# A change to a kernel

A Trainium2 kernel in raw Bass. Each change is traced through the code before it is run; then its result is given, and at the end why.

## The inputs

From the reference program:

~~~python
D_MODEL = 1024
BATCH = 1
SEQ = 1024
DEPTH = 2
CHUNK = 64
N_META = 16
N_A_LAYERS = DEPTH // 2
N_B_LAYERS = DEPTH - N_A_LAYERS
GDN_HEADS = 8
GDN_HEAD_DIM = 128
GDN_WIDTH = GDN_HEADS * GDN_HEAD_DIM
CONV_WIDTH = 4
SB_HEADS = 16
SB_HEAD_DIM = 64
SB_WIDTH = SB_HEADS * SB_HEAD_DIM
SB_BLOCK = 128
D_FF = -(-(8 * D_MODEL) // (3 * 256)) * 256
GDN_IN_COLS = 4 * GDN_WIDTH + 2 * GDN_HEADS
EPS = 1e-6
kernel_name = "yoco_gdn_stickbreaking_hybrid"
_drawn_inputs = setup_inputs
def setup_inputs(seed: int = 0) -> dict:
    key = jax.random.key(seed)
    ks = jax.random.split(key, 20)
    f32 = jnp.float32
    dense = lambda k, shape, fan_in: jax.random.normal(k, shape, f32) * (fan_in ** -0.5)
    gain = lambda k, shape: 1.0 + 0.02 * jax.random.normal(k, shape, f32)
    dt = jnp.exp(jax.random.uniform(ks[5], (N_A_LAYERS, GDN_HEADS), f32, math.log(1e-3), math.log(1e-1)))
    return {
        "x": jax.random.normal(ks[0], (BATCH, SEQ, D_MODEL), f32),
        "meta_tokens": jax.random.normal(ks[1], (N_META, D_MODEL), f32),
        "gdn_norm_g": gain(ks[2], (N_A_LAYERS, D_MODEL)),
        "gdn_w_in": dense(ks[3], (N_A_LAYERS, D_MODEL, GDN_IN_COLS), D_MODEL),
        "gdn_conv_w": dense(ks[4], (N_A_LAYERS, CONV_WIDTH, 3 * GDN_WIDTH), CONV_WIDTH),
        "gdn_a_log": jnp.log(jax.random.uniform(ks[6], (N_A_LAYERS, GDN_HEADS), f32, 1.0, 16.0)),
        "gdn_dt_bias": dt + jnp.log(-jnp.expm1(-dt)),
        "gdn_onorm_g": gain(ks[7], (N_A_LAYERS, GDN_HEAD_DIM)),
        "gdn_w_out": dense(ks[8], (N_A_LAYERS, GDN_WIDTH, D_MODEL), GDN_WIDTH),
        "kv_norm_g": gain(ks[9], (D_MODEL,)),
        "w_kv": dense(ks[10], (D_MODEL, 2 * SB_WIDTH), D_MODEL),
        "sb_norm_g": gain(ks[11], (N_B_LAYERS, D_MODEL)),
        "sb_w_q": dense(ks[12], (N_B_LAYERS, D_MODEL, SB_WIDTH), D_MODEL),
        "sb_w_o": dense(ks[13], (N_B_LAYERS, SB_WIDTH, D_MODEL), SB_WIDTH),
        "ffn_norm_g": gain(ks[14], (DEPTH, D_MODEL)),
        "ffn_w_gate_up": dense(ks[15], (DEPTH, D_MODEL, 2 * D_FF), D_MODEL),
        "ffn_w_down": dense(ks[16], (DEPTH, D_FF, D_MODEL), D_FF),
        "final_norm_g": gain(ks[17], (D_MODEL,)),
    }
def setup_inputs(seed=0):
    import zlib
    import numpy as np
    out = dict(_drawn_inputs(seed))
    spreads = {}
    factors = {'gdn_onorm_g': 4.438,
     'kv_norm_g': 5.395,
     'sb_norm_g': 8.0,
     'ffn_norm_g': 3.021,
     'final_norm_g': 2.872}
    for name, (base, spread) in spreads.items():
        noise = np.random.default_rng([zlib.crc32(name.encode()), seed]).standard_normal(out[name].shape)
        drawn = base * np.exp(spread * noise) if base else spread * noise
        out[name] = __import__('jax').numpy.asarray(drawn.astype(out[name].dtype))
    for name, factor in factors.items():
        out[name] = (out[name] * factor).astype(out[name].dtype)
    return out
~~~

## The kernel

This version passes the check below. Parts that the changes do not touch are left out, as marked.

~~~python
import concourse.bass as bass
from concourse import mybir
from contextlib import ExitStack
F32 = mybir.dt.float32
F32R = mybir.dt.float32r
BF16 = mybir.dt.bfloat16
ALU = mybir.AluOpType
ACT = mybir.ActivationFunctionType
D = 1024
KT = D // 128
SEQ = 1024
META = 16
L = SEQ + META
GH, GD = 8, 128
FF = 2816
EPS = 1e-6
C = 104
# ... lines 18 to 26 left out
ALL_CH = [(0, 348), (348, 346), (694, 346)]
SEQ_CH = [(META, 512), (META + 512, 512)]
SEQ_NCH = [(META + 256 * i, 256) for i in range(4)]
FG = FF // 256
# ... lines 31 to 39 left out
P_IN = Phase(32, 4, ALL_CH, None)
P_GO = Phase(8, 4, ALL_CH, P_IN)
P_F0 = Phase(6 * FG, 6, ALL_CH, P_GO, 4 * FG)
P_KV = Phase(16, 4, ALL_CH, P_F0)
P_Q = Phase(8, 4, SEQ_CH, P_KV)
P_O = Phase(8, 4, SEQ_CH, P_Q)
# ... lines 46 to 83 left out
def trunk(nc, x, meta_tokens, gdn_norm_g, gdn_w_in, gdn_conv_w, gdn_a_log, gdn_dt_bias, gdn_onorm_g,
# ... lines 85 to 92 left out
    w_in = gdn_w_in[0].rearrange("(k p) n -> p k n", p=128)
# ... lines 94 to 100 left out
    with ctx:
        def sem(name):
            return ctx.enter_context(nc.semaphore(name))
        def keep(name, shape, dt=F32):
            return ctx.enter_context(nc.sbuf_tensor(name, shape, dt))
        hT = keep("hT", [128, KT, L])
        ident = keep("ident", [128, 128])
        ones = keep("ones", [128, 128])
        identb = keep("identb", [128, 128], BF16)
        maskb = keep("maskb", [128, 128], BF16)
        pvec = keep("pvec", [128, 121 + 24])
        epsc = keep("epsc", [128, 4])
        CONV, GN, ON, KVN, SBN, FN, FIN = 0, 96, 104, 105, 113, 121, 137
        with ExitStack() as a:
            def over_x(name, shape, dt=F32):
                return a.enter_context(nc.sbuf_tensor(name, shape, dt))
            with ExitStack() as b:
# ... lines 118 to 131 stand in the diff
                gts = b.enter_context(nc.sbuf_tensor("gts", [C, NC, 8], F32))
                gT = b.enter_context(nc.sbuf_tensor("gT", [8 * NC, C], F32))
            with ExitStack() as b:
                raw45 = [b.enter_context(nc.sbuf_tensor(f"raw{s}", [128, D], F32)) for s in (4, 5)]
            WL45 = [over_x(f"WL{s}", [128, D], F32R) for s in (4, 5)]
            WH45 = [over_x(f"WH{s}", [128, D], F32R) for s in (4, 5)]
            gact = over_x("gact", [128, L])
            aact = over_x("aact", [128, L])
            AH = over_x("AH", [128, 2, L], F32R)
            AL = over_x("AL", [128, 2, L], F32R)
# ... lines 142 to 147 left out
        with ExitStack() as a:
            def att_x(name, shape, dt=F32):
                return a.enter_context(nc.sbuf_tensor(name, shape, dt))
# ... lines 151 to 166 left out
        with ExitStack() as a:
            def head_only(name, shape):
                return a.enter_context(nc.sbuf_tensor(name, shape, F32))
# ... lines 170 to 178 left out
        XL = keep("XL", [128, KT, L], F32R)
        with ExitStack() as a:
            rs = a.enter_context(nc.sbuf_tensor("rs", [128, L], F32))
            sqa = a.enter_context(nc.sbuf_tensor("sqa", [128, L], F32))
            sqt = a.enter_context(nc.sbuf_tensor("sqt", [128, 512], F32))
        with ExitStack() as a:
            def gdn_const(name, shape, dt=F32):
                return a.enter_context(nc.sbuf_tensor(name, shape, dt))
            tri = gdn_const("tri", [C, C])
            negm = gdn_const("negm", [C, C])
# ... lines 189 to 197 stand in the diff
            def key_query(tag):
                with ExitStack() as b:
                    kr = [b.enter_context(nc.sbuf_tensor(f"kraw{tag}{i}", [128, L], F32)) for i in range(2)]
                return (kr, [att(f"KL{tag}{i}", [128, L], F32R) for i in range(2)],
                        [att(f"KH{tag}{i}", [128, L], F32R) for i in range(2)],
# ... lines 203 to 219 left out
        with ExitStack() as a:
            def core(name, shape, dt=F32):
                return a.enter_context(nc.sbuf_tensor(name, shape, dt))
# ... lines 223 to 254 left out
        WH = [keep(f"WH{s}", [128, D], F32R) for s in range(4)] + WH45
        YH = keep("YH", [128, KT, L], F32R)
        YL = keep("YL", [128, KT, L], F32R)
        PS = ctx.enter_context(nc.psum_tensor("PS", [128, 8, 512], F32))
        raw_in = [sem(f"raw_in{s}") for s in range(6)]
        w_gain, w_hi, w_lo, mm_chunk, taken, d_mm, d_add = (sem(n) for n in (
            "w_gain", "w_hi", "w_lo", "mm_chunk", "taken", "d_mm", "d_add"))
        y_hi, y_lo, sq_r, acc_r, ss_r, ssln, r_r = (sem(n) for n in (
            "y_hi", "y_lo", "sq_r", "acc_r", "ss_r", "ssln", "r_r"))
        c_dt = sem("c_dt")
# ... lines 265 to 270 stand in the diff
        ob = sem("ob")
        stored = [sem("stored0"), sem("stored1")]
        gate_r, silu_g, gate_2, act_a, act_h, act_l = (sem(n) for n in (
# ... lines 274 to 283 stand in the diff
                  "sq m0 lt qk sm2").split():
            cs[n] = [sem(f"c_{n}{g}") for g in range(2)]
        c_load, c_loadv, c_gb, c_gs, c_gate, c_s0, x_hi, x_lo = (sem(n) for n in (
            "c_load", "c_loadv", "c_gb", "c_gs", "c_gate", "c_s0", "x_hi", "x_lo"))
        def by_head(t):
            return t.rearrange("p (h j) -> p h j", h=HG)
        t_load = [sem("t_load0"), sem("t_load1")]
        (t_vload, t_hi, t_lo, t_dv, t_zero, t_z, t_kp, t_p, t_tr, t_ca, t_pv, t_ot, t_oh, t_ol) = (
            sem(f"t_{n}") for n in "vload hi lo dv zero z kp p tr ca pv ot oh ol".split())
# ... lines 293 to 295 left out
        qraw, bias = [qraw0, qraw1], [bias0, bias1]
# ... lines 297 to 308 left out
        def weights_of(ph, j):
            w = {P_GO: w_go, P_KV: w_kvv, P_Q: w_q, P_O: w_o}[ph]
            return w[:, :, ds(j * 128, 128)]
        def slot3(t):
            return t[:, :].rearrange("p (k n) -> p k n", k=KT)
        TILES = [(0, META, 8)] + [(META + 128 * t, 128, t) for t in range(8)]
        IN_JOBS = [(h, s) for h in range(GH) for s in range(3)] + [(h, 3) for h in range(GH)]
        QKV = 3 * GH
        GO_ORDER = [(0, 0), (0, 1), (1, 0), (1, 1), (0, 2), (1, 2)] + [(l, ch) for l in range(2, 8) for ch in range(3)]
# ... lines 318 to 348 stand in the diff
                    sp.dma_start(s_g.rearrange("c h j -> (c h) j"), gT[:, :]).then_inc(c_gs, 16)
                if j == 30:
                    for b in range(2):
                        sp.wait_ge(stored[b], 8 * QKV)
# ... lines 353 to 355 left out
                    sp.dma_start(gBc[:, :, :], s_g[0:1].broadcast_to([128, 8, C])).then_inc(c_gb, 16)
            for b in range(2):
                sp.wait_ge(stored[b], 16 * 16)
            sp.wait_ge(mm_chunk, P_GO.mm0)
# ... lines 360 to 364 left out
            for c in range(1, NC):
# ... lines 366 to 368 left out
                sp.dma_start(gBc[:, :, :], s_g[c:c + 1].broadcast_to([128, 8, C])).then_inc(c_gb, 16)
# ... lines 370 to 454 left out
            sp.wait_ge(mm_chunk, P_O.mm0)
# ... lines 456 to 469 left out
            sp.dma_start(gB[:, :], final_norm_g.rearrange("(a n) -> a n", a=1).broadcast_to([128, D])).then_inc(c_dt, 16)
            for t in range(QB):
                sp.wait_ge(x_cpv, 9 + t + 1)
# ... lines 473 to 478 left out
        def _(pool):
            pool.memset(ones[:, :], 1.0).then_inc(cst, 1)
            pool.memset(ident[:, :], 0.0).then_inc(cst, 1)
            pool.memset(negm[:, :], 0.0).then_inc(cst, 1)
            pool.memset(tri[:, :], 1.0).then_inc(cst, 1)
            pool.memset(lvl[:, :, :], 1.0).then_inc(cst, 1)
            pool.memset(maskb[:, :], NEG).then_inc(cst, 1)
# ... lines 486 to 492 stand in the diff
                               pattern=[[-1, 128]], channel_multiplier=1).then_inc(cst2, 1)
            pool.affine_select(out=tri[:, :], in_=tri[:, :], compare_op=ALU.is_ge, fill=0.0, base=0,
                               pattern=[[1, C]], channel_multiplier=-1).then_inc(cst2, 1)
            pool.affine_select(out=negm[:, :], in_=negm[:, :], compare_op=ALU.is_ge, fill=NEG, base=0,
                               pattern=[[1, C]], channel_multiplier=-1).then_inc(cst2, 1)
            pool.affine_select(out=maskb[:, :], in_=maskb[:, :], compare_op=ALU.is_ge, fill=0.0, base=0,
                               pattern=[[1, 128]], channel_multiplier=-1).then_inc(cst2, 1)
            n = 5
            for v in range(LEVELS):
                b = 1 << v
                for col0, cnt, w in level_blocks(b):
                    if w <= b:
                        pool.memset(lvl[:, v, col0:C], 0.0).then_inc(cst2, 1)
# ... lines 506 to 508 left out
                    pool.affine_select(out=view, in_=view, compare_op=ALU.is_ge, fill=0.0, base=-col0,
                                       pattern=[[-2 * b, cnt], [0, w]], channel_multiplier=1).then_inc(cst2, 1)
                    pool.wait_ge(cst2, n + 1)
                    pool.affine_select(out=view, in_=view, compare_op=ALU.is_ge, fill=0.0, base=col0 + b - 1,
                                       pattern=[[2 * b, cnt], [0, w]], channel_multiplier=-1).then_inc(cst2, 1)
                    pool.wait_ge(cst2, n + 2)
                    pool.memset(view[:, :, 0:b], 0.0).then_inc(cst2, 1)
# ... lines 516 to 527 stand in the diff
                    pool.wait_ge(cs["ss"][g], h)
                src = Xqk[:, :, :].rearrange("p (w h) j -> p w h j", w=2)[:, :, HG * g:HG * g + HG, :]
                pool.tensor_tensor(sq[g][:, :, :].rearrange("p w (h j) -> p w h j", h=HG), src, src,
                                   ALU.mult).then_inc(cs["sq"][g], 1)
            for j, (h, s) in enumerate(IN_JOBS):
# ... lines 533 to 538 left out
            pool.wait_ge(mm_chunk, P_GO.mm0)
            for g in range(2):
                pool.memset(S[g][:, :], 0.0).then_inc(c_s0, 1)
            def mask(c, k, g):
# ... lines 543 to 548 left out
                pool.tensor_tensor(by_head(LT[g][:, (k - 1) % LTB, :]), by_head(NT[c % 2][g][:, :]),
                                   lvl[:, k, :].unsqueeze(1).broadcast_to([C, HG, C]), ALU.mult).then_inc(cs["lt"][g], 1)
            def first_mask(h, g):
# ... lines 552 to 554 left out
                pool.tensor_tensor(by_head(U[h % 2][g][:, :]), by_head(NT[h % 2][g][:, :]),
                                   lvl[:, 0, :].unsqueeze(1).broadcast_to([C, HG, C]), ALU.mult).then_inc(cs["m0"][g], 1)
# ... lines 557 to 661 left out
            pool.wait_ge(mm_chunk, P_O.mm0)
# ... lines 663 to 670 left out
            def result(j):
                pool.wait_ge(t_ot, 4 * (j + 1))
                pool.tensor_copy(XH[:, j, META:L], oT[:, :]).then_inc(t_oh, 1)
                pool.wait_ge(t_oh, j + 1)
                pool.tensor_tensor(XL[:, j, META:L], oT[:, :], XH[:, j, META:L].bitcast(F32), ALU.subtract).then_inc(t_ol, 1)
# ... lines 676 to 685 left out
        def _(act):
            def hi(s, count):
                act.wait_ge(raw_in[s], count)
                act.activation(WH[s][:, :], raw[s][:, :], ACT.Copy).then_inc(w_hi, 1)
            def hi_scaled(s, count):
                act.wait_ge(w_gain, count)
                act.activation(WH[s][:, :], raw[s][:, :], ACT.Copy).then_inc(w_hi, 1)
            def rsqrt(dst, sums, i):
                act.wait_ge(ss_r, i + 1)
# ... lines 695 to 720 stand in the diff
                if j < QKV:
                    act.wait_ge(conv, 4 * (j + 1))
                else:
                    act.wait_ge(taken, TAKEN0[P_IN] + 3 * (j + 1))
                if j > 1:
                    act.wait_ge(stored[b], 16 * (j // 2))
                act.activation(obuf[:, b, :], cac[:, :], ACT.Silu).then_inc(ob, 1)
                if j + 4 < len(IN_JOBS):
                    hi_scaled(j % 4, j + 5)
            def norms(h, g):
                act.wait_ge(cs["ss"][g], h + 1)
                if g or h:
                    act.wait_ge(cs["kn"][1 - g], h + g)
                b0 = 4 if g and h else 6
# ... lines 735 to 741 stand in the diff
            act.activation(t80[1][:, :, :], t80[1][:, :, :], ACT.Exp, scale=-1.0).then_inc(sml, 1)
            act.activation(t80[2][:, :, :], ab[:, :, 8:16], ACT.Exp, scale=-1.0).then_inc(sml, 1)
# ... lines 744 to 754 stand in the diff
                    norms(0, j // 2 - 14)
            act.preload_act_table_set(LOG_EXP)
            def decays(h, g):
# ... lines 758 to 762 left out
                act.activation(by_head(EG[g][:, :]), gBc[:, HG * g:HG * g + HG, :], ACT.Exp)
                act.activation(egl[:, h % 3, HG * g:HG * g + HG].unsqueeze(2), gBc[:, HG * g:HG * g + HG, C - 1:C],
                               ACT.Exp).then_inc(cs["eg"][g], 1)
            def masked(h, g):
                act.wait_ge(cs["dm"][g], h + 1)
                act.activation(kdx[g][:, :], kdx[g][:, :], ACT.Exp).then_inc(cs["dec"][g], 1)
                act.activation(dec[g][:, :], dec[g][:, :], ACT.Exp).then_inc(cs["dec"][g], 1)
            def values(h, g):
# ... lines 771 to 773 left out
                act.activation(V[h % 2][g][:, :], PS[0:C, 7, :], ACT.Copy).then_inc(cs["vt"][g], 1)
            def copy_x(c, v, g):
                act.wait_ge(cs["x"][g], 6 * c + v + 1)
                act.activation(Xs[g][:, :], PS[0:C, 2 * g, 0:GW], ACT.Copy).then_inc(cs["xc"][g], 1)
            def copy_t(c, v, g):
                act.wait_ge(cs["ut"][g], 6 * c + v + 2)
                act.activation(T[g][:, :], PS[0:C, 2 * g, 0:GW], ACT.Copy).then_inc(cs["tc"][g], 1)
            def result(t, g):
# ... lines 782 to 785 left out
                act.activation(osq[g][:, :], PS[:, 4 + g + 2 * (t == NC - 1), 0:GW], ACT.Square).then_inc(cs["oc"][g], 1)
                act.activation(o[g][:, :], PS[:, 4 + g + 2 * (t == NC - 1), 0:GW], ACT.Copy).then_inc(cs["oc"][g], 1)
# ... lines 788 to 916 left out
            def split_keys(j, b):
                kr, _, KH, QS = keys_of(j)
# ... lines 919 to 978 left out
            def result(ch):
                act.wait_ge(t_ot, 4 * PAIRS - 2 * ch)
                act.wait_ge(t_lo, 4 * PAIRS)
                act.activation(XH[:, PAIRS - 1, META + 512 * ch:META + 512 * ch + 512], oT[:, 512 * ch:512 * ch + 512],
                               ACT.Copy).then_inc(t_oh, 1)
# ... lines 984 to 989 left out
            for t in range(QB):
                b = OUT_BANK[t]
                act.wait_ge(x_tr, 20 + t + 1)
                if t >= 4:
                    act.wait_ge(o_out[t % 4], 16)
                act.activation(fo[:, t % 4, :], PSf[:, 512 * b:512 * b + D], ACT.Square, accum_out=fsq[:, t:t + 1]).then_inc(sq_r, 1)
                act.wait_ge(sq_r, SQ_END + t + 1)
                act.activation(fsq[:, t:t + 1], fsq[:, t:t + 1], ACT.Ln, bias=epsc[:, 0:1], scale=1.0 / D).then_inc(ssln, 1)
                act.wait_ge(ssln, R_END + t + 1)
                act.activation(fsq[:, t:t + 1], fsq[:, t:t + 1], ACT.Exp, scale=-0.5).then_inc(r_r, 1)
        @block.vector
        def _(dve):
            def lo(s, count):
                dve.wait_ge(w_hi, count)
                dve.tensor_tensor(WL[s][:, :], raw[s][:, :], WH[s][:, :].bitcast(F32), ALU.subtract).then_inc(w_lo, 1)
            def gain(s, col, count):
# ... lines 1006 to 1047 stand in the diff
                if s == 3:
# ... lines 1049 to 1063 stand in the diff
                            y = dve.tensor_scalar(cac[:, :], cin[:, 0:L], w, None, ALU.mult)
                        else:
                            dve.wait_ge(conv, 4 * j + i)
                            y = dve.scalar_tensor_tensor(cac[:, :], cin[:, i:i + L], w, cac[:, :], ALU.mult, ALU.add)
                        y.then_inc(conv, 1)
                if j + 3 < len(IN_JOBS):
                    lo((j + 3) % 4, j + 4)
                if j + 4 < len(IN_JOBS):
                    gain(j % 4, GN, 16 * (j // 4 + 2))
            def unit(h, g):
# ... lines 1074 to 1076 left out
                    dve.wait_ge(cs["tr"][g], h)
                    dve.wait_ge(cs["qk"][g], 2 * h)
                dve.tensor_tensor(KQ[g][:, :, 0, :], Xqk[:, 8 + HG * g:8 + HG * g + HG, :], by_head(rr[:, 1, :]), ALU.mult)
                dve.scalar_tensor_tensor(KQ[g][:, :, 1, :], Xqk[:, HG * g:HG * g + HG, :], GD ** -0.5, by_head(rr[:, 0, :]),
# ... lines 1081 to 1086 stand in the diff
            dve.wait_ge(c_dt, 32)
            dve.wait_ge(ab_cp, 4)
# ... lines 1089 to 1095 stand in the diff
            dve.tensor_tensor(t80[0][:, :, :], t80[0][:, :, :], t80[1][:, :, :], ALU.add).then_inc(sml, 1)
            dve.tensor_scalar(t80[2][:, :, :], t80[2][:, :, :], 1.0, None, ALU.add).then_inc(sml, 1)
            dve.wait_ge(sml, 9)
            dve.scalar_tensor_tensor(gts[:, :, :], t80[0][:, :, :], -1.0, alog[:, :].unsqueeze(1).broadcast_to([C, NC, 8]),
                                     ALU.mult, ALU.mult).then_inc(sml, 1)
# ... lines 1101 to 1107 stand in the diff
            dve.wait_ge(sml, SMALL)
            dve.wait_ge(mm_chunk, P_GO.mm0)
            def differences(h, g):
                dve.wait_ge(c_gb, 16 * (h + 1))
# ... lines 1112 to 1114 left out
                for i in range(HG):
                    dve.scalar_tensor_tensor(dec[g][:, i * C:(i + 1) * C], gBc[0:C, HG * g + i, :],
                                             sm[:, h, HG * g + i:HG * g + i + 1], negm[:, :], ALU.subtract, ALU.add)
                dve.tensor_tensor(kdx[g][:, :].unsqueeze(2), gBc[0:C, HG * g:HG * g + HG, C - 1:C],
                                  sm[:, h, HG * g:HG * g + HG].unsqueeze(2), ALU.subtract).then_inc(cs["dm"][g], 1)
            def scores(h, g):
# ... lines 1121 to 1132 left out
                dve.tensor_tensor(attn[p][g][:, :].rearrange("p (b h j) -> p b h j", b=2, h=2),
                                  PS[0:C, b0:b0 + 2, 0:GW].rearrange("p b (h w j) -> p b h w j", h=2, w=2)[:, :, :, 1, :],
                                  dec[g][:, :].rearrange("p (b h j) -> p b h j", b=2, h=2), ALU.mult).then_inc(cs["att"][g], 1)
            def keys(h, g):
# ... lines 1137 to 1140 left out
                dve.tensor_tensor(by_head(Kd[h % 2][g][:, :]), by_head(PS[0:C, 6, :]),
                                  kdx[g][:, :].unsqueeze(2).broadcast_to([C, HG, 128]), ALU.mult).then_inc(cs["kd"][g], 1)
# ... lines 1143 to 1173 left out
            def low(ch, g):
                t0, n = ALL_CH[ch]
                dve.wait_ge(x_hi, 2 * ch + g + 1)
                dve.tensor_tensor(XL[:, HG * g:HG * g + HG, t0:t0 + n], onx[:, HG * g:HG * g + HG, t0:t0 + n],
                                  XH[:, HG * g:HG * g + HG, t0:t0 + n].bitcast(F32), ALU.subtract).then_inc(x_lo, 1)
# ... lines 1179 to 1228 left out
            def residual(ph, col, yc):
# ... lines 1230 to 1233 left out
                def add(l, ch):
# ... lines 1235 to 1262 left out
            def ffn(ph, layer):
# ... lines 1264 to 1287 left out
                def add(g, u, banks=banks):
# ... lines 1289 to 1379 left out
            def outputs(j, ch):
# ... lines 1381 to 1385 left out
                for w, (q0, q1) in enumerate(((0, 96), (96, 128))):
                    v = bias[j % 2][:, w, 4 * ch:4 * ch + 4].unsqueeze(2).broadcast_to([128, 4, q1 - q0])
                    dve.tensor_tensor(dst[:, :, q0:q1], src[:, :, q0:q1], v, ALU.add).then_inc(t_ot, 1)
# ... lines 1389 to 1395 left out
            for ch in (1, 0):
# ... lines 1397 to 1399 left out
                dve.tensor_tensor(XL[:, PAIRS - 1, cols], oT[:, 512 * ch:512 * ch + 512], XH[:, PAIRS - 1, cols].bitcast(F32),
                                  ALU.subtract).then_inc(t_ol, 1)
# ... lines 1402 to 1406 left out
        def _(pe):
            def chunk(s, bank, t0, n, hi=YH, low=YL, late=None):
                for k in range(KT):
                    if late and k == KT - 1:
                        pe.wait_ge(*late)
                    wh, wl = WH[s][:, 128 * k:128 * k + 128], WL[s][:, 128 * k:128 * k + 128]
                    xh, xl = hi[:, k, t0:t0 + n], low[:, k, t0:t0 + n]
                    pe.matmul(PS[:, bank, 0:n], wl, xh, start=(k == 0), stop=False)
# ... lines 1415 to 1459 stand in the diff
                    pe.wait_ge(taken, TAKEN0[P_IN] + 3 * j + ch - 5)
                    chunk(j % 4, 3 * (j % 2) + ch, t0, n)
            def key_sums(h, g):
                b0 = 4 if g and h else 6
# ... lines 1464 to 1469 left out
                    pe.wait_ge(cs["oc"][1], 2 * h - 2)
                elif g == 1 and h:
                    pe.wait_ge(cs["att"][1], h)
                elif g == 1:
# ... lines 1474 to 1492 stand in the diff
            def hd(t, h, w=C):
                return t[:, h * w:(h + 1) * w]
            def key_products(h, g):
                b0 = 4 if g else 6
# ... lines 1497 to 1718 left out
            def scores(U):
                j, u = divmod(U, NU)
                h, i = UNITS[u]
                _, KL, KH, QS = keys_of(j)
# ... lines 1723 to 1728 left out
                c0 = 0
                while c0 < n:
# ... lines 1731 to 1738 left out
                    c0 = c1
# ... lines 1740 to 1767 left out
            def weigh(U):
# ... lines 1769 to 1771 left out
                bank, c0 = 6 + i // 4, 128 * (i % 4)
# ... lines 1773 to 1871 left out
~~~

## The check

Each version is built for the chip and then run in the instruction-level simulator with its race detector on. The run must end, and the outputs must be finite and agree with the reference within bounds. A version can fail by a data race, a semaphore race, a deadlock, NaN or inf, wrong values, a read of memory that it has not written, or a refusal by the build. The simulator fills memory that was never written with NaN and refuses most reads of bytes that still belong to an earlier tile.

## Change 1, to the kernel above

~~~diff
--- before.py
+++ after.py
@@ -118,14 +118,14 @@
                 xin = b.enter_context(nc.sbuf_tensor("xin", [128, 9, D], F32))
                 prow = b.enter_context(nc.sbuf_tensor("prow", [128, 128], F32))
                 prow2 = b.enter_context(nc.sbuf_tensor("prow2", [24, 128], F32))
-                sqx = b.enter_context(nc.sbuf_tensor("sqx", [128, 2, KT, 128], F32))
+                sqx = b.enter_context(nc.sbuf_tensor("sqx", [128, D], F32))
             with ExitStack() as b:
                 b.enter_context(nc.sbuf_tensor("xpad", [128, KT, L], F32))
                 obuf = b.enter_context(nc.sbuf_tensor("obuf", [128, 2, L], F32))
                 cin = b.enter_context(nc.sbuf_tensor("cin", [128, L + 3], F32))
                 cac = b.enter_context(nc.sbuf_tensor("cac", [128, L], F32))
                 rsA = b.enter_context(nc.sbuf_tensor("rsA", [128, L], F32))
-                abT = b.enter_context(nc.sbuf_tensor("abT", [16, L], F32))
+                abT = b.enter_context(nc.sbuf_tensor("abT", [128, L], F32))
                 alog = b.enter_context(nc.sbuf_tensor("alog", [C, 8], F32))
                 dtb = b.enter_context(nc.sbuf_tensor("dtb", [C, 8], F32))
                 t80 = [b.enter_context(nc.sbuf_tensor(f"t80_{i}", [C, NC, 8], F32)) for i in range(3)]
@@ -189,9 +189,10 @@
             lvl = gdn_const("lvl", [C, LEVELS, C])
             ab = gdn_const("ab", [C, NC, 16])
             sm = gdn_const("sm", [C, NC, 40])
-            wab = gdn_const("wab", [128, KT, 16])
-            wabH = gdn_const("wabH", [128, KT, 16], F32R)
-            wabL = gdn_const("wabL", [128, KT, 16], F32R)
+            wab = gdn_const("wab", [128, KT, 32])
+            rcol = gdn_const("rcol", [128, 16])
+            rdiag = gdn_const("rdiag", [128, 2, 128])
+            pick = gdn_const("pick", [128, 16])
         with ExitStack() as a:
             def att(name, shape, dt=F32):
                 return a.enter_context(nc.sbuf_tensor(name, shape, dt))
@@ -265,6 +266,7 @@
         x_in = [sem(f"x_in{i}") for i in range(3)]
         p_in, cst, cst2, x_tr, x_cpa, x_cpv, p_cp = (sem(n) for n in (
             "p_in", "cst", "cst2", "x_tr", "x_cpa", "x_cpv", "p_cp"))
+        y_lp, x_ss, x_rc, x_dg, x_rb, x_r = (sem(n) for n in ("y_lp", "x_ss", "x_rc", "x_dg", "x_rb", "x_r"))
         ab_in, ab_h, ab_l, ab_mm, ab_cp, sml = (sem(n) for n in (
             "ab_in", "ab_h", "ab_l", "ab_mm", "ab_cp", "sml"))
         conv = sem("conv")
@@ -274,10 +276,10 @@
             "gate_r", "silu_g", "gate_2", "act_a", "act_h", "act_l"))
         o_out = [sem(f"o_out{i}") for i in range(4)]
         block = ctx.enter_context(nc.Block())
-        SQ0 = {"x": 0, P_GO: 9, P_F0: 33, P_O: 36}
+        SQ0 = {P_GO: 0, P_F0: 24, P_O: 27}
         ACC0 = {P_GO: 0, P_F0: 21, P_O: 30}
-        R0 = {"x": 0, P_GO: 9, P_F0: 12, P_O: 15}
-        SQ_END, R_END = 52, 17
+        R0 = {P_GO: 0, P_F0: 3, P_O: 6}
+        SQ_END, R_END = 43, 8
         Y0 = {"x": 0, P_GO: 9, P_F0: 19, P_O: 22}
         cs = {}
         for n in ("ss kk tr x xu ut ks up op sp oss rn eg dec vt xc tc oc orn dm kn nt att u1 u kd r us snew on "
@@ -318,31 +320,28 @@
         PLACE = {P_GO: {lc: i for i, lc in enumerate(GO_ORDER)},
                  P_O: {(l, ch): 2 * l + ch for l in range(8) for ch in range(2)}}
         X_GROUP = [0, 0, 0, 0, 1, 1, 1, 2, 2]
+        ON_POOL = (2, 4, 6, 8)
+        OPENED = {(0, 0): 1, (1, 0): 2, (0, 1): 3, (1, 1): 4, (0, 2): 5, (1, 2): 6}
+        Y_NEED = [(3, 1), (4, 3), (5, 4)]
         @block.sync
         def _(sp):
             def in_weight(j):
                 h, s = IN_JOBS[j]
                 sp.dma_start(slot3(raw[j % 4]), w_in[:, :, h * 128 + s * D:h * 128 + s * D + 128]).then_inc(raw_in[j % 4], 16)
-            sp.dma_start(prow[0:96, :], gdn_conv_w[0].rearrange("w (t p) -> (w t) p", p=128)).then_inc(p_in, 16)
-            for col, v in ((GN, gdn_norm_g[0]), (KVN, kv_norm_g), (SBN, sb_norm_g[0])):
-                sp.dma_start(prow[col:col + 8, :], v.rearrange("(t p) -> t p", p=128)).then_inc(p_in, 16)
-            sp.dma_start(prow[ON:ON + 1, :], gdn_onorm_g).then_inc(p_in, 16)
-            sp.dma_start(prow2[0:16, :], ffn_norm_g.rearrange("l (t p) -> (l t) p", p=128)).then_inc(p_in, 16)
-            sp.dma_start(prow2[16:24, :], final_norm_g.rearrange("(t p) -> t p", p=128)).then_inc(p_in, 16)
             xv = x[0].rearrange("(t p) n -> p t n", p=128)
             sp.dma_start(xin[0:META, 8, :], meta_tokens).then_inc(x_in[0], 16)
             sp.dma_start(xin[:, 0:3, :], xv[:, 0:3]).then_inc(x_in[0], 16)
             in_weight(0)
-            sp.dma_start(wab[:, :, :], w_in[:, :, 4 * D:4 * D + 16]).then_inc(ab_in, 16)
             sp.dma_start(xin[:, 3:6, :], xv[:, 3:6]).then_inc(x_in[1], 16)
             in_weight(1)
             sp.dma_start(xin[:, 6:8, :], xv[:, 6:8]).then_inc(x_in[2], 16)
             in_weight(2)
             in_weight(3)
+            sp.dma_start(wab[:, :, 0:16], w_in[:, :, 4 * D:4 * D + 16]).then_inc(ab_in, 16)
             sp.dma_start(alog[:, :], gdn_a_log[0:1, :].broadcast_to([C, 8])).then_inc(c_dt, 16)
             sp.dma_start(dtb[:, :], gdn_dt_bias[0:1, :].broadcast_to([C, 8])).then_inc(c_dt, 16)
             for j in range(4, 4 * GH):
-                sp.wait_ge(mm_chunk, 3 * (j - 3))
+                sp.wait_ge(mm_chunk, OPENED[j - 4, 2] if j < 6 else 3 * (j - 3))
                 in_weight(j)
                 if j == 12:
                     sp.wait_ge(sml, SMALL)
@@ -486,7 +485,9 @@
             pool.memset(identb[:, :], 0.0).then_inc(cst, 1)
             pool.memset(epsc[:, 0:1], EPS).then_inc(cst, 1)
             pool.memset(epsc[:, 1:2], 1.0).then_inc(cst, 1)
-            pool.wait_ge(cst, 9)
+            pool.memset(rcol[:, :], 0.0).then_inc(cst, 1)
+            pool.memset(wab[:, :, 16:32], 0.0).then_inc(cst, 1)
+            pool.wait_ge(cst, 11)
             pool.affine_select(out=ident[:, :], in_=ident[:, :], compare_op=ALU.not_equal, fill=1.0, base=0,
                                pattern=[[-1, 128]], channel_multiplier=1).then_inc(cst2, 1)
             pool.affine_select(out=identb[:, :], in_=identb[:, :], compare_op=ALU.not_equal, fill=1.0, base=0,
@@ -516,12 +517,11 @@
                     n += 3
             assert n == CONSTS, n
             pool.wait_ge(cst2, n)
-            for i, (t0, n, _) in enumerate(TILES):
-                pool.wait_ge(x_cpa, i + 1)
-                pool.wait_ge(x_cpv, i + 1)
-                if i >= 2:
-                    pool.wait_ge(ss_r, i - 1)
-                pool.tensor_tensor(sqx[:, i % 2, :, 0:n], hT[:, :, t0:t0 + n], hT[:, :, t0:t0 + n], ALU.mult).then_inc(sq_r, 1)
+            for i in ON_POOL:
+                t0, n, _ = TILES[i]
+                pool.wait_ge(y_hi, i + 1)
+                pool.tensor_tensor(YL[:, :, t0:t0 + n], hT[:, :, t0:t0 + n], YH[:, :, t0:t0 + n].bitcast(F32),
+                                   ALU.subtract).then_inc(y_lp, 1)
             def squares(h, g):
                 pool.wait_ge(c_load, 16 * (h + 1))
                 if h:
@@ -695,26 +695,40 @@
                 act.activation(dst, sums, ACT.Ln, bias=epsc[:, 0:1], scale=1.0 / D).then_inc(ssln, 1)
                 act.wait_ge(ssln, i + 1)
                 act.activation(dst, dst, ACT.Exp, scale=-0.5).then_inc(r_r, 1)
+            act.dma_start(prow[0:96, :], gdn_conv_w[0].rearrange("w (t p) -> (w t) p", p=128)).then_inc(p_in, 16)
+            for col, v in ((GN, gdn_norm_g[0]), (KVN, kv_norm_g), (SBN, sb_norm_g[0])):
+                act.dma_start(prow[col:col + 8, :], v.rearrange("(t p) -> t p", p=128)).then_inc(p_in, 16)
+            act.dma_start(prow[ON:ON + 1, :], gdn_onorm_g).then_inc(p_in, 16)
+            act.dma_start(prow2[0:16, :], ffn_norm_g.rearrange("l (t p) -> (l t) p", p=128)).then_inc(p_in, 16)
+            act.dma_start(prow2[16:24, :], final_norm_g.rearrange("(t p) -> t p", p=128)).then_inc(p_in, 16)
             act.preload_act_table_set(LOG_EXP)
-            act.wait_ge(cst, 9)
+            act.wait_ge(cst, 11)
             for i, (t0, n, _) in enumerate(TILES):
-                act.wait_ge(x_tr, 2 * i + 3)
-                act.activation(hT[:, 0:4, t0:t0 + n], PS[:, 2 * (i % 3), :].rearrange("p (k n) -> p k n", k=4)[:, :, 0:n],
+                act.wait_ge(x_tr, 2 * i + (1 if i < 2 else 3))
+                act.activation(hT[:, 0:4, t0:t0 + n], PS[:, 4 + 2 * (i % 2), :].rearrange("p (k n) -> p k n", k=4)[:, :, 0:n],
                                ACT.Copy).then_inc(x_cpa, 1)
+                if i == 3:
+                    hi_scaled(0, 1)
                 act.wait_ge(x_cpa, i + 1)
                 act.wait_ge(x_cpv, i + 1)
                 act.activation(YH[:, :, t0:t0 + n], hT[:, :, t0:t0 + n], ACT.Copy).then_inc(y_hi, 1)
+                if i == 5:
+                    hi_scaled(1, 2)
+            for i, (t0, n, t) in enumerate(TILES):
                 if i:
-                    u0, un, _ = TILES[i - 1]
-                    rsqrt(rsA[:, u0:u0 + un], PS[:, 6 + (i - 1) % 2, 0:un], i - 1)
-                if i == 3:
-                    hi_scaled(0, 1)
-                if i == 6:
-                    hi_scaled(1, 2)
-            rsqrt(rsA[:, t0:t0 + n], PS[:, 6, 0:n], 8)
-            act.wait_ge(ab_h, 1)
-            act.activation(wabH[:, :, :], wab[:, :, :], ACT.Copy).then_inc(ab_h, 1)
+                    act.wait_ge(x_ss, i)
+                act.activation(sqx[0:n, :], xin[0:n, t, :], ACT.Square, accum_out=rcol[0:n, i:i + 1]).then_inc(x_ss, 1)
+            act.wait_ge(x_ss, 9)
+            act.activation(rcol[:, 0:9], rcol[:, 0:9], ACT.Ln, bias=epsc[:, 0:1], scale=1.0 / D).then_inc(x_rc, 1)
+            act.wait_ge(x_rc, 1)
+            act.activation(rcol[:, 0:9], rcol[:, 0:9], ACT.Exp, scale=-0.5).then_inc(x_rc, 1)
             hi_scaled(2, 3)
+            act.wait_ge(x_rb, 4)
+            act.activation(rsA[:, META:META + 512], PS[:, 6, :], ACT.Copy).then_inc(x_r, 1)
+            act.wait_ge(x_rb, 8)
+            act.activation(rsA[:, META + 512:L], PS[:, 7, :], ACT.Copy).then_inc(x_r, 1)
+            act.wait_ge(x_rb, 9)
+            act.activation(rsA[:, 0:META], PS[:, 6, 0:META], ACT.Copy).then_inc(x_r, 1)
             hi_scaled(3, 4)
             def in_job(j):
                 b = j % 2
@@ -735,7 +749,8 @@
                 act.activation(rr[:, :, :], PS[:, b0:b0 + 2, 0:GW], ACT.Ln, bias=epsc[:, 0:1]).then_inc(cs["rn"][g], 1)
                 act.wait_ge(cs["rn"][g], 2 * h + 1)
                 act.activation(rr[:, :, :], rr[:, :, :], ACT.Exp, scale=-0.5).then_inc(cs["rn"][g], 1)
-            in_job(0)
+            for j in range(4):
+                in_job(j)
             act.preload_act_table_set(LOG_EXP)
             act.wait_ge(c_dt, 32)
             act.wait_ge(sml, 2)
@@ -744,11 +759,12 @@
             act.activation(alog[:, :], alog[:, :], ACT.Exp).then_inc(sml, 1)
             act.wait_ge(sml, 5)
             act.activation(t80[1][:, :, :], t80[1][:, :, :], ACT.Ln, bias=epsc[0:C, 1:2]).then_inc(sml, 1)
-            in_job(1)
+            in_job(4)
+            in_job(5)
             act.wait_ge(sml, 13)
             act.activation(sm[:, :, 0:8], PS[0:C, 7, 0:8 * NC].rearrange("p (c h) -> p c h", h=8), ACT.Copy).then_inc(sml, 1)
             act.activation(gT[:, :], PS[0:8 * NC, 6, 0:C], ACT.Copy).then_inc(sml, 1)
-            for j in range(2, len(IN_JOBS)):
+            for j in range(6, len(IN_JOBS)):
                 in_job(j)
                 if j in (28, 30):
                     act.preload_act_table_set(LOG_EXP)
@@ -1006,42 +1022,57 @@
                 dve.wait_ge(raw_in[s], count)
                 dve.tensor_tensor(slot3(raw[s]), slot3(raw[s]), pvec[:, col:col + KT].unsqueeze(2).broadcast_to([128, KT, 128]),
                                   ALU.mult).then_inc(w_gain, 1)
-            dve.wait_ge(x_tr, 2)
-            dve.tensor_copy(pvec[:, 0:121], PS[:, 6, 0:121]).then_inc(p_cp, 1)
-            dve.tensor_copy(pvec[:, 121:145], PS[:, 7, 0:24]).then_inc(p_cp, 1)
-            dve.wait_ge(p_cp, 2)
             def low(i):
                 t0, n, _ = TILES[i]
                 dve.wait_ge(y_hi, i + 1)
                 dve.tensor_tensor(YL[:, :, t0:t0 + n], hT[:, :, t0:t0 + n], YH[:, :, t0:t0 + n].bitcast(F32),
                                   ALU.subtract).then_inc(y_lo, 1)
             for i, (t0, n, _) in enumerate(TILES):
-                dve.wait_ge(x_tr, 2 * i + 4)
+                dve.wait_ge(x_tr, 2 * i + (2 if i < 2 else 4))
                 dve.tensor_copy(hT[:, 4:8, t0:t0 + n],
-                                PS[:, 2 * (i % 3) + 1, :].rearrange("p (k n) -> p k n", k=4)[:, :, 0:n]).then_inc(x_cpv, 1)
-                if i:
-                    low(i - 1)
+                                PS[:, 5 + 2 * (i % 2), :].rearrange("p (k n) -> p k n", k=4)[:, :, 0:n]).then_inc(x_cpv, 1)
+                if i == 1:
+                    dve.wait_ge(x_tr, 6)
+                    dve.tensor_copy(pvec[:, 0:121], PS[:, 0, 0:121]).then_inc(p_cp, 1)
+                    dve.tensor_copy(pvec[:, 121:145], PS[:, 1, 0:24]).then_inc(p_cp, 1)
+                    dve.wait_ge(p_cp, 2)
+                if i == 2:
+                    gain(0, GN, 16)
+                if i not in ON_POOL:
+                    low(i)
                 if i == 3:
-                    gain(0, GN, 16)
+                    lo(0, 1)
+                if i == 4:
+                    gain(1, GN, 16)
                 if i == 5:
-                    lo(0, 1)
-                if i == 6:
-                    gain(1, GN, 16)
-            low(8)
+                    lo(1, 2)
+                if i == 7:
+                    gain(2, GN, 16)
+            dve.sem_inc(y_lo, len(ON_POOL))
+            dve.tensor_tensor(pick[:, :], ident[:, 0:16], ident[:, 32:48], ALU.add).then_inc(p_cp, 1)
+            dve.wait_ge(p_cp, 3)
+            dve.tensor_tensor(pick[:, :], pick[:, :], ident[:, 64:80], ALU.add).then_inc(p_cp, 1)
             dve.wait_ge(ab_in, 16)
-            dve.tensor_tensor(wab[:, :, :], wab[:, :, :], pvec[:, GN:GN + KT].unsqueeze(2).broadcast_to([128, KT, 16]),
+            dve.tensor_tensor(wab[:, :, 0:16], wab[:, :, 0:16], pvec[:, GN:GN + KT].unsqueeze(2).broadcast_to([128, KT, 16]),
                               ALU.mult).then_inc(ab_h, 1)
-            lo(1, 2)
-            dve.wait_ge(ab_h, 2)
-            dve.tensor_tensor(wabL[:, :, :], wab[:, :, :], wabH[:, :, :].bitcast(F32), ALU.subtract).then_inc(ab_l, 1)
-            gain(2, GN, 16)
+            dve.wait_ge(p_cp, 4)
+            dve.tensor_tensor(pick[:, :], pick[:, :], ident[:, 96:112], ALU.add).then_inc(p_cp, 1)
             gain(3, GN, 16)
+            for i in (1, 2, 3, 4, 5, 6, 7, 8, 0):
+                b = i % 2
+                dve.wait_ge(x_rc, 2)
+                if 2 < i:
+                    dve.wait_ge(x_rb, i - 2)
+                if i == 0:
+                    dve.wait_ge(x_rb, 8)
+                dve.tensor_scalar(rdiag[:, b, :], ident[:, :], rcol[:, i:i + 1], None, ALU.mult).then_inc(x_dg, 1)
+            dve.memset(cin[:, 0:3], 0.0).then_inc(p_cp, 1)
             lo(2, 3)
-            dve.memset(cin[:, 0:3], 0.0).then_inc(p_cp, 1)
-            for ch, (t0, n) in enumerate(ALL_CH):
+            lo(3, 4)
+            def decay_rows(ch):
+                t0, n = ALL_CH[ch]
                 dve.wait_ge(ab_mm, ch + 1)
-                dve.wait_ge(r_r, 9)
-                dve.tensor_tensor(abT[:, t0:t0 + n], PS[0:16, 3 + ch, 0:n], rsA[0:16, t0:t0 + n], ALU.mult).then_inc(ab_cp, 1)
+                dve.tensor_tensor(abT[:, t0:t0 + n], PS[:, 6 + ch % 2, 0:n], rsA[:, t0:t0 + n], ALU.mult).then_inc(ab_cp, 1)
             def in_job(j):
                 h, s = IN_JOBS[j]
                 dst, o = (cin, 3) if s < 3 else (cac, 0)
@@ -1049,15 +1080,17 @@
                     dve.wait_ge(ob, j)
                 elif j:
                     dve.wait_ge(conv, 4 * j)
+                else:
+                    dve.wait_ge(x_r, 3)
                 for ch, (t0, n) in enumerate(ALL_CH):
-                    dve.wait_ge(mm_chunk, 3 * j + ch + 1)
+                    dve.wait_ge(mm_chunk, OPENED[j, ch] if j < 2 else 3 * j + ch + 1)
                     dve.tensor_tensor(dst[:, o + t0:o + t0 + n], PS[:, 3 * (j % 2) + ch, 0:n], rsA[:, t0:t0 + n],
                                       ALU.mult).then_inc(taken, 1)
                 if s < 3:
                     dve.wait_ge(taken, TAKEN0[P_IN] + 3 * j + 3)
                     if j:
                         dve.wait_ge(ob, j)
-                    dve.wait_ge(p_cp, 3)
+                    dve.wait_ge(p_cp, 6)
                     for i in range(4):
                         w = pvec[:, CONV + 24 * i + 8 * s + h:CONV + 24 * i + 8 * s + h + 1]
                         if i == 0:
@@ -1081,6 +1114,12 @@
                                          ALU.mult, ALU.mult).then_inc(cs["kn"][g], 1)
             dve.sem_inc(taken, TAKEN0[P_IN])
             in_job(0)
+            decay_rows(0)
+            decay_rows(1)
+            in_job(1)
+            in_job(2)
+            decay_rows(2)
+            in_job(3)
             dve.wait_ge(ab_mm, 4)
             dve.tensor_copy(ab[:, :, :], PS[0:C, 6, 0:16 * NC].rearrange("p (c n) -> p c n", n=16)).then_inc(ab_cp, 1)
             a3, b3 = ab[:, :, 0:8], ab[:, :, 8:16]
@@ -1089,7 +1128,7 @@
             dve.tensor_tensor(t80[0][:, :, :], a3, dtb[:, :].unsqueeze(1).broadcast_to([C, NC, 8]), ALU.add).then_inc(sml, 1)
             dve.wait_ge(sml, 1)
             dve.scalar_tensor_tensor(t80[1][:, :, :], t80[0][:, :, :], -1.0, t80[0][:, :, :], ALU.mult, ALU.max).then_inc(sml, 1)
-            in_job(1)
+            in_job(4)
             dve.wait_ge(sml, 6)
             dve.tensor_scalar(t80[0][:, :, :], t80[0][:, :, :], 0.0, None, ALU.max).then_inc(sml, 1)
             dve.wait_ge(sml, 7)
@@ -1101,7 +1140,7 @@
             dve.reciprocal(sm[:, :, 16:24], t80[2][:, :, :]).then_inc(sml, 1)
             dve.wait_ge(sml, 11)
             dve.tensor_scalar(sm[:, :, 8:16], sm[:, :, 16:24], -1.0, None, ALU.mult).then_inc(sml, 1)
-            for j in range(2, len(IN_JOBS)):
+            for j in range(5, len(IN_JOBS)):
                 in_job(j)
                 if j in (28, 30):
                     unit(0, j // 2 - 14)
@@ -1415,45 +1454,70 @@
                     pe.matmul(PS[:, bank, 0:n], wh, xl, start=False, stop=False)
                     m = pe.matmul(PS[:, bank, 0:n], wh, xh, start=False, stop=(k == KT - 1))
                 m.then_inc(mm_chunk, 1)
-            pe.wait_ge(cst2, 1)
-            pe.wait_ge(p_in, 16 * 7)
-            pe.transpose(PS[:, 6, 0:121], prow[0:121, :], ident[0:121, 0:121]).then_inc(x_tr, 1)
-            pe.transpose(PS[:, 7, 0:24], prow2[:, :], ident[0:24, 0:24]).then_inc(x_tr, 1)
-            def sums(i):
-                n = TILES[i][1]
-                pe.wait_ge(sq_r, i + 1)
-                if i >= 2:
-                    pe.wait_ge(ssln, i - 1)
-                for k in range(KT):
-                    m = pe.matmul(PS[:, 6 + i % 2, 0:n], ones[:, :], sqx[:, i % 2, k, 0:n], start=(k == 0), stop=(k == KT - 1))
-                m.then_inc(ss_r, 1)
-            for i, (t0, n, t) in enumerate(TILES):
+            def turn_in(i):
+                t0, n, t = TILES[i]
                 if i in (0, 4, 7):
                     pe.wait_ge(x_in[X_GROUP[i]], 32 if i == 0 else 16)
-                if i >= 3:
-                    pe.wait_ge(x_cpa, i - 2)
-                    pe.wait_ge(x_cpv, i - 2)
+                if i >= 2:
+                    pe.wait_ge(x_cpa, i - 1)
+                    pe.wait_ge(x_cpv, i - 1)
                 for half in range(2):
                     for k in range(4):
                         f = 4 * half + k
-                        m = pe.transpose(PS[:, 2 * (i % 3) + half, 128 * k:128 * k + n], xin[0:n, t, 128 * f:128 * f + 128],
+                        m = pe.transpose(PS[:, 4 + 2 * (i % 2) + half, 128 * k:128 * k + n], xin[0:n, t, 128 * f:128 * f + 128],
                                          ident[0:n, 0:n])
                     m.then_inc(x_tr, 1)
-                if i == 1:
+            def first_chunk(j, ch):
+                t0, n = ALL_CH[ch]
+                pe.wait_ge(w_lo, j + 1)
+                pe.wait_ge(y_lo, Y_NEED[ch][0])
+                pe.wait_ge(y_lp, Y_NEED[ch][1])
+                if j == 0 and ch == 0:
                     pe.wait_ge(p_cp, 2)
-                if i:
-                    sums(i - 1)
-            sums(8)
-            pe.wait_ge(ab_l, 1)
-            pe.wait_ge(y_lo, 9)
-            for ch, (t0, n) in enumerate(ALL_CH):
-                for k in range(KT):
-                    xh, xl = YH[:, k, t0:t0 + n], YL[:, k, t0:t0 + n]
-                    o = PS[0:16, 3 + ch, 0:n]
-                    pe.matmul(o, wabL[:, k, :], xh, start=(k == 0), stop=False)
-                    pe.matmul(o, wabH[:, k, :], xl, start=False, stop=False)
-                    m = pe.matmul(o, wabH[:, k, :], xh, start=False, stop=(k == KT - 1))
+                if j == 1 and ch:
+                    pe.wait_ge(x_cpa, 9)
+                    pe.wait_ge(x_cpv, 9)
+                chunk(j, 3 * j + ch, t0, n)
+            def spread_r(i):
+                n = TILES[i][1]
+                c0 = 128 * ((i - 1) % 4) if i else 0
+                pe.wait_ge(x_dg, i if i else 9)
+                if i == 0:
+                    pe.wait_ge(x_r, 2)
+                pe.matmul(PS[:, 6 if i < 5 else 7, c0:c0 + n], ones[:, :], rdiag[:, i % 2, 0:n], start=True, stop=True).then_inc(x_rb, 1)
+            def decay_products(ch):
+                t0, n = ALL_CH[ch]
+                pe.wait_ge(ab_h, 1)
+                pe.wait_ge(x_r, 3)
+                if ch == 2:
+                    pe.wait_ge(ab_cp, 1)
+                for k in range(2):
+                    for q in range(4):
+                        f = 2 * q + k
+                        m = pe.matmul(PS[32 * q:32 * q + 32, 6 + ch % 2, 0:n], wab[:, f, :], hT[:, f, t0:t0 + n], start=(k == 0),
+                                      stop=(k == 1), tile_position=(0, 32 * q))
                 m.then_inc(ab_mm, 1)
+            pe.wait_ge(cst2, 1)
+            turn_in(0)
+            turn_in(1)
+            pe.wait_ge(p_in, 16 * 7)
+            pe.transpose(PS[:, 0, 0:121], prow[0:121, :], ident[0:121, 0:121]).then_inc(x_tr, 1)
+            pe.transpose(PS[:, 1, 0:24], prow2[:, :], ident[0:24, 0:24]).then_inc(x_tr, 1)
+            turn_in(2)
+            turn_in(3)
+            turn_in(4)
+            turn_in(5)
+            first_chunk(0, 0)
+            turn_in(6)
+            turn_in(7)
+            first_chunk(1, 0)
+            turn_in(8)
+            first_chunk(0, 1)
+            first_chunk(1, 1)
+            first_chunk(0, 2)
+            first_chunk(1, 2)
+            for i in (1, 2, 3, 4, 5, 6, 7, 8, 0):
+                spread_r(i)
             def in_job(j):
                 pe.wait_ge(w_lo, j + 1)
                 for ch, (t0, n) in enumerate(ALL_CH):
@@ -1474,19 +1538,23 @@
                     pe.wait_ge(cs["rn"][0], 1)
                 pe.matmul(PS[:, b0, 0:GW], ones[:, :], sq[g][:, 0, :], start=True, stop=True)
                 pe.matmul(PS[:, b0 + 1, 0:GW], ones[:, :], sq[g][:, 1, :], start=True, stop=True).then_inc(cs["ss"][g], 1)
-            in_job(0)
+            decay_products(0)
+            decay_products(1)
+            in_job(2)
+            decay_products(2)
+            in_job(3)
             pe.wait_ge(ab_cp, 3)
-            pe.wait_ge(ssln, 9)
+            pe.wait_ge(p_cp, 6)
             for c in range(NC):
-                m = pe.transpose(PS[0:C, 6, 16 * c:16 * c + 16], abT[0:16, c * C:(c + 1) * C], ident[0:16, 0:16])
+                m = pe.matmul(PS[0:C, 6, 16 * c:16 * c + 16], abT[:, c * C:(c + 1) * C], pick[:, :], start=True, stop=True)
             m.then_inc(ab_mm, 1)
-            in_job(1)
-            in_job(2)
+            in_job(4)
+            in_job(5)
             pe.wait_ge(cst2, CONSTS)
             pe.wait_ge(sml, 12)
             pe.matmul(PS[0:C, 7, 0:8 * NC], tri[:, :], gts[:, :, :].rearrange("p c h -> p (c h)"), start=True, stop=True)
             pe.matmul(PS[0:8 * NC, 6, 0:C], gts[:, :, :].rearrange("p c h -> p (c h)"), tri[:, :], start=True, stop=True).then_inc(sml, 1)
-            for j in range(3, len(IN_JOBS)):
+            for j in range(6, len(IN_JOBS)):
                 in_job(j)
                 if j in (28, 30):
                     key_sums(0, j // 2 - 14)
~~~

### Trace

1. Hunks in order.
 - SBUF: `sqx` shrinks to [128, D]; `abT` goes to 128 partitions.
 - `wab` widens to 32 columns, `wabH`/`wabL` go, and `rcol`, `rdiag`, `pick` arrive.
 - Semaphores `y_lp, x_ss, x_rc, x_dg, x_rb, x_r` are added. `SQ0`, `R0`, `SQ_END`, `R_END` drop by 9.
 - sync: the `prow` loads move to the scalar queue, and the reload waits use `OPENED`.
 - pool: two memsets are added; the squares become four `YL` tiles.
 - scalar: tile banks 4 to 7, row squares, `rsA` copies, and a new job order.
 - vector: new prologue, `pick`, `rdiag`, an explicit `lo(3, 4)`, `decay_rows`.
 - tensor: `turn_in`, `first_chunk`, `spread_r`, `decay_products`.

2. Overlay. `xin` covers 0 to 36864 B, `prow` and `prow2` reach 37888, and `sqx` reaches 41984. On the other side `xpad` ends at 33280, `obuf` at 41600, and `cin` starts there. Does `dve.memset(cin[:, 0:3]...)` hit `sqx` while Square writes it? The vector engine first passes `wait_ge(x_rc, 2)`, which follows `x_ss` 9, so every Square is finished. `rsA` and `abT` lie above 41984. The constants grow from 1536 to 2176 B; the total cannot be formed from the printed lines.

3. Tile transposes. `x_tr` is 2 after tile 0, 4 after tile 1, 6 after the two `prow` transposes, 8 after tile 2 and 20 after tile 8. Scalar waits 1, 3, 7, ..., 19; vector waits 2, 4, 8, ..., 20. Banks are 4/5 for even i and 6/7 for odd i. Tile 2 waits for `x_cpa` 1 and `x_cpv` 1, and tile 8 waits for 7, so each bank is drained before reuse. `p_in` reaches 1+3+1+2 = 7 increments of 16.

4. Opening chunks. Job 0 uses banks 0, 1, 2. Banks 0 and 1 held the `pvec` sources, and `p_cp` 2 frees them. Job 1 uses 3, 4, 5; banks 4 and 5 wait for both copies to reach 9. `mm_chunk` runs (0,0)=1, (1,0)=2, (0,1)=3, (1,1)=4, (0,2)=5, (1,2)=6, equal to `OPENED`. Chunk 0 covers columns 0..348, tiles 0 to 3: vector has 0, 1, 3 (3) and pool has 2 (1). Chunk 1 ends at 694, in tile 6: vector 4, pool 3. Chunk 2 needs 5 and 4. `Y_NEED` agrees.

5. `dve.sem_inc(y_lo, len(ON_POOL))` lifts the sum to 9 for later phases. Can it stand in for `low(7)`? The tensor engine waits `y_lo` 5 for chunk 2. Between `low(7)` and the `sem_inc` stand a gain and the tile 8 copy, whose `x_tr` 20 does not depend on `low(7)`. The Trainium skill's PSUM page says a sequencer-only increment waits for dispatch, not completion, of earlier engine instructions. So 4+4 = 8 could pass the wait with `low(7)` in flight. This stays open as a possible fault; it depends on how `sem_inc` is lowered.

6. Row norms. `rcol` is zeroed before `cst` 11, which the scalar engine awaits. For tile 0 only rows 0..15 are filled; other rows become rsqrt(EPS), finite, and `ident` removes them from columns 0:16. `rdiag` slots: i=3 waits `x_rb` 1, i=8 waits 6, i=0 waits 8, each the previous user of that slot. Bank 6 takes i=1..4 and bank 7 takes 5..8; i=0 returns to bank 6 after `x_r` 2. Nothing overlaps there.

7. Decay products. Four column tiles each write one quadrant of bank 6 or 7 with a start at k=0. The PSUM page makes the cleared region bank × quadrant, so the four groups are independent. `wab` columns 16:32 are zeroed before `cst` 11, which precedes `cst2` 1. `pick` has ones at p = 32q+j, so the product sums the four partials. Chunk 2 returns to bank 6 after `ab_cp` 1. The output matmul waits for `ab_cp` 3 and `p_cp` 6 (2 + 3 + 1). `abT` is complete on 128 partitions.

8. Job order. Tensor job 5 needs `taken` up to 12, from vector job 3. Vector job 4 needs scalar work only through job 3 for `w_hi` 8. Scalar job 5 needs vector job 5, which needs `sml` 11, reached without scalar `sml` 13. No cycle appears.

9. Weight splits. How many times is `lo` called in the input phase? Before, the prologue gave `lo(0,1)`, `lo(1,2)`, `lo(2,3)`, and `lo((j + 3) % 4, j + 4)` gave 29 for j=0..28: 32 in all, one per weight. Now the prologue adds `lo(3, 4)`, while that in-job line is unchanged and gives `lo(3, 4)` again at j=0. `w_lo` ends at 33. From job 4 onward, `wait_ge(w_lo, j + 1)` is met by the split of weight j-1.

10. Does that expose the input phase? The duplicate writes equal bytes into `WL[3]`; `taken` 3 in vector job 0 comes between the two writes. Tensor job 3 also waits for `taken` 4, from vector job 1, after the duplicate. Tensor job 4 waits for `taken` 7, from vector job 2, after `lo(0, 5)` in vector job 1. Job 31 waits for `taken` 88, from job 29, after the split in job 28. Vector instructions are strict FIFO, so the bank wait covers the weight here.

11. Later phases share `w_lo`, with absolute counts starting from 32 input weights. The first output-projection wait would be 33, already reached by the surplus increment. Each later wait is satisfied one split early, and the tensor engine may read `WL[s]` while the vector engine still writes it, unless a bank wait happens to cover it as in step 10. Those schedules (six slots in the FFN, phase starts) are in lines left out, so neither cover nor exposure can be shown.

12. Weighing. Shapes, banks, tile needs and job order hold up. Two ordering weaknesses remain: the surplus `w_lo`, which is certain as a count and likely to expose a weight read over the later phases, and the `y_lo` top-up. The first would be reported as unordered access to `WL`; the second as a data or semaphore race. The forecast is a data race, with a pass possible if every later bank wait covers the lost count.

Verdict before the run: it fails with a data race (chance of passing: 42 in 100).

### Result

The version read memory that it had not written, or went out of bounds.

~~~text
RuntimeError: Attempt to read data for sbuf tensor raw3 (id: 173) accessed memory that's potentially conflicting with
  - WL3 (line 105, 
~~~

## Trying a fix

The message, cut after `(line 105,`, refuses a read of `raw3` because its bytes belong to `WL3`; line 105 is the return in `keep`, so it names the declaration of `WL3`. Printed lines close `raw45` before opening `WL45`, so `lo` splits in place there; slots 0 to 3 likely share bytes alike. The prologue's added `lo(3, 4)` turns `raw3` into `WL3`. Vector `in_job(0)` then calls `lo((j + 3) % 4, j + 4)`, again `lo(3, 4)`, and reads `raw3` before any reload. Step 9 counted the duplicate; step 10 wrongly took its bytes as equal. Repair must leave one split per weight and `w_lo` at 32. Removing the added call does both and leaves the regular in-job formula whole. The other three prologue splits occur once.

~~~diff
--- before.py
+++ after.py
@@ -1069,5 +1069,4 @@
             dve.memset(cin[:, 0:3], 0.0).then_inc(p_cp, 1)
             lo(2, 3)
-            lo(3, 4)
             def decay_rows(ch):
                 t0, n = ALL_CH[ch]
~~~

Weight 3 is split once, in vector job 0, after `w_hi` 4, which the scalar engine gives before its own job 0. Tensor job 3 still gets `w_lo` 4, and three prologue splits plus 29 in-job splits make 32 for the later phases. No wait cycle arises. What remains is anything the early stop hid: the `y_lo` top-up by `sem_inc` beside `low(7)`, and later counts in left-out lines. The printed totals agree, so a pass is more likely than not. Chance of passing: 77 in 100.

The patched version passed the check.

The run confirms that one split of weight 3 passes the check; the patched version was not run on a chip. The patch cures the fault and adds no wait. It gives up only the prologue split of weight 3, which now falls at the end of vector job 0. Guarding the in-job call at j = 0 would be the other place to mend. That slots 0 to 3 share bytes is a guess at left-out lines, which the message supports.

## Why change 1 failed

The check's rule decides: it refuses most reads of bytes that another tensor's write has taken over, and it refused this one. Before the change, each weight was split once per load, and the slot's next load came before its next split.

A chip would be harmed (not run): by arithmetic, the second pass stores low minus high, so `WL3` plus `WH3` comes to about the low part alone, and job 3's product is wrong.

The trace in hindsight. Step 9 found the duplicated call, then step 10 dismissed its data effect: "The duplicate writes equal bytes into `WL[3]`". That assumed `raw[3]` still held the scaled weight. The printed `raw45` and `WL45` allocations show the low part placed over the raw buffer. `WL3` itself is placed by a left-out line, but that pattern demanded the question for slot 3 before any claim of equal bytes.

Step 11 looked instead for a race in later phases from the 33rd `w_lo`. The surplus count is real, and the repair removes it, but the run stopped on the earlier fault. Step 12 weighed only the ordering faults and forecast a data race, so the verdict had the failure right and its kind wrong.

Step 5's doubt about `dve.sem_inc(y_lo, len(ON_POOL))` concerns a line that stands unchanged in the patched version. The check accepts it. Step 5 left the doubt open because it missed a second wait. The first chunk that needs tile 7 also waits for `y_lp` 4. The pool engine gives that after `y_hi` 9, which the scalar engine gives after `x_cpv` 9, and that comes from the vector engine's tile 8 copy, behind `low(7)` in the same strict FIFO queue. An early top-up of `y_lo` therefore does not let chunk 2 read past `low(7)`. It is separate from this failure.

To carry over. When a change hoists a call out of a loop into a prologue, list the loop's calls again for a duplicate. If the operation writes over its own source's bytes, a repeat may not be idempotent, so check which tensors share an address before calling it harmless.
